# A change to a kernel

A Trainium2 kernel in raw Bass. Each change is traced through the code before it is run; then its result is given, and at the end why.

## The inputs

From the reference program:

~~~python
D_MODEL = 1024
BATCH = 1
SEQ = 512
DEPTH = 2
F32 = jnp.float32
NORM_EPS = 1e-6
ROPE_THETA = 10000.0
HEAD_DIM = 64
ATTN_BLOCK = 128
A_HEADS = 8
A_KV_HEADS = 2
IDX_HEADS = 8
IDX_DIM = 64
A_TOPK_MAX = 256
B_WIDTH = 512
B_GROUP = 16
B_GROUPS = B_WIDTH // B_GROUP
B_STATE = 64
C_HEADS = 8
C_KV_HEADS = 2
CMP_LEN = 32
CMP_STRIDE = 16
CMP_HIDDEN = 256
SLC_LEN = 64
SLC_TOPN = 16
WIN = 512
C_BLOCK = 64
FORCE_SCORE = 1e9
D_HEADS = 4
D_KDIM = 64
D_VDIM = 128
GATE_RANK = 16
GATE_TAU = 16.0
GLA_CHUNK = 32
PEER_HEADS = 8
PEER_KEYS = 128
PEER_EXPERTS = PEER_KEYS * PEER_KEYS
PEER_QDIM = 256
PEER_TOPK = 16
PEER_BLOCK = 128
MIX_WIDTH = A_HEADS * HEAD_DIM + B_WIDTH
EVEN_COLS = (A_HEADS * HEAD_DIM, A_KV_HEADS * HEAD_DIM, A_KV_HEADS * HEAD_DIM,
             IDX_HEADS * IDX_DIM, IDX_DIM, IDX_HEADS, B_WIDTH)
kernel_name = 'hybrid_dsa_s5_nsa_gla_peer'
~~~

The reference program's inputs, by name, type and shape:

~~~text
x: float32 [1, 512, 1024]
l0_mix_norm: float32 [1024]
l0_w_in: float32 [1024, 1864]
l0_a_q_gain: float32 [64]
l0_a_k_gain: float32 [64]
l0_s5_log_dt: float32 [32]
l0_s5_a_re: float32 [32, 64]
l0_s5_a_im: float32 [32, 64]
l0_s5_b_re: float32 [32, 64, 16]
l0_s5_b_im: float32 [32, 64, 16]
l0_s5_c_re: float32 [32, 16, 64]
l0_s5_c_im: float32 [32, 16, 64]
l0_s5_d: float32 [32, 16]
l0_s5_w_glu: float32 [512, 512]
l0_s5_b_glu: float32 [512]
l0_w_out: float32 [1024, 1024]
l0_ffn_norm: float32 [1024]
l0_peer_wq: float32 [1024, 2048]
l0_peer_subkeys: float32 [8, 2, 128, 128]
l0_peer_u: float32 [16384, 1024]
l0_peer_v: float32 [16384, 1024]
l1_mix_norm: float32 [1024]
l1_w_in: float32 [1024, 2856]
l1_c_q_gain: float32 [64]
l1_c_k_gain: float32 [64]
l1_nsa_cmp_pos: float32 [32, 64]
l1_nsa_k_w1: float32 [2048, 256]
l1_nsa_k_w2: float32 [256, 64]
l1_nsa_v_w1: float32 [2048, 256]
l1_nsa_v_w2: float32 [256, 64]
l1_gla_w_gate: float32 [16, 256]
l1_gla_b_gate: float32 [256]
l1_gla_o_gain: float32 [128]
l1_w_out: float32 [1024, 1024]
l1_ffn_norm: float32 [1024]
l1_peer_wq: float32 [1024, 2048]
l1_peer_subkeys: float32 [8, 2, 128, 128]
l1_peer_u: float32 [16384, 1024]
l1_peer_v: float32 [16384, 1024]
~~~

## The kernel

This version passes the check below. Parts that the changes do not touch are left out, as marked.

~~~python
from contextlib import ExitStack
import numpy as np
import concourse.bass as bass
from concourse import mybir
F32 = mybir.dt.float32
F32R = mybir.dt.float32r
U32 = mybir.dt.uint32
ALU = mybir.AluOpType
ACT = mybir.ActivationFunctionType
AX = mybir.AxisListType
ds = bass.ds
P = 128
D = 1024
KD = D // P
SEQ = 512
NT = SEQ // P
HD = 64
# ... lines 18 to 20 left out
TAKEN = -3e38
LEAD = 1
S5_G, S5_C, S5_P = 32, 16, 64
S5_L = 8
S5_NC = SEQ // S5_L
S5_GP = S5_G // 2
WIDTH_B = S5_G * S5_C
L0_COLS = dict(q=(0, 512), k=(512, 128), v=(640, 128), iq=(768, 512), ik=(1280, 64), iw=(1344, 8), u=(1352, 512))
# ... lines 29 to 31 left out
L0_WIDTH = 1352
L1_WIDTH = 2856
TOPK_ATT = 128
CMP_LEN, CMP_STRIDE, CMP_HID = 32, 16, 256
NCMP = (SEQ - CMP_LEN) // CMP_STRIDE + 1
GLA_H, GLA_K, GLA_V, GLA_C = 4, 64, 128, 32
GLA_N = SEQ // GLA_C
PEER_H, PEER_K, PEER_TOP = 8, 128, 16
NLIST = 2 * PEER_H
PART_T = 64
# ... lines 42 to 54 stand in the diff
        return [self.stack.enter_context(self.nc.psum_tensor(f"{self.tag}_{name}{i}", [P, 512], F32))
                for i in range(n)]
    def sem(self, name):
        Tiles.opened.append(self.nc.alloc_semaphore(f"{self.tag}_{name}"))
        return Tiles.opened[-1]
    def sems(self, name, n):
        return [self.sem(f"{name}{i}") for i in range(n)]
    def lead(self, name, by=LEAD):
        sem = self.sem(name)
        self.nc.sync.sem_inc(sem, by)
        return sem
# ... lines 66 to 72 stand in the diff
    Tiles.opened.clear()
    nc.all_engine_barrier()
class Chain:
    def __init__(self, eng, sem):
        self.eng, self.sem, self.n, self.off = eng, sem, 0, 0
    def put(self, ins):
        self.n += 1
        ins.then_inc(self.sem, 1)
    def link(self, ins):
        self.put(ins)
# ... lines 83 to 88 left out
class Consts:
    def __init__(self, nc, t, tables):
        self.loaded = t.stack.enter_context(nc.semaphore("constants_loaded"))
        self.n = 16 * len(tables)
        self.tile, self.src = {}, tables
        for name, ap in tables.items():
            self.tile[name] = t.sb(name, list(ap.shape))
# ... lines 96 to 108 left out
def load_all(nc, t, c, x_in, x):
    x_loaded = t.sem("x_loaded")
    with nc.Block() as block:
        @block.sync
        def _(sp):
            sp.dma_start(x[:], x_in.rearrange("(t p) d -> p t d", p=P)).then_inc(x_loaded, 16)
            for name, ap in c.src.items():
                sp.dma_start(c[name][:], ap).then_inc(c.loaded, 16)
            sp.wait_ge(x_loaded, 16)
            sp.wait_ge(c.loaded, c.n)
# ... lines 119 to 125 left out
def normed_transpose(nc, c, tag, x, gain_dram, hT):
    with Tiles(nc, tag) as t:
# ... lines 128 to 130 left out
        bank = t.banks("turned", 4)
        gain_in, ms_ready, root_ready = t.sem("gain_in"), t.sem("ms_ready"), t.sem("root_ready")
        dve, turned, taken, normed = t.sem("dve"), t.sem("turned"), t.sems("taken", 4), t.sem("normed")
        high = t.sem("high")
        block = t.block()
        @block.sync
        def _(sp):
            sp.dma_start(gain[:], gain_dram.partition_broadcast(P)).then_inc(gain_in, 16)
        @block.vector
        def _(v):
# ... lines 141 to 151 left out
            for k in range(KD):
                v.wait_ge(high, k + 1)
                v.tensor_tensor(hT[1][:, k, :], bank[k % 4][:], hT[0][:, k, :].bitcast(F32),
                                ALU.subtract).then_inc(taken[k % 4], 1)
        @block.scalar
        def _(act):
            act.wait_ge(ms_ready, 1)
            act.activation(root[:], ms[:], ACT.Sqrt).then_inc(root_ready, 1)
            for k in range(KD):
                act.wait_ge(turned, k + 1)
                act.copy(hT[0][:, k, :], bank[k % 4][:]).then_inc(high, 1)
        @block.tensor
        def _(pe):
            c.there(pe)
            pe.wait_ge(normed, NT)
            for k in range(KD):
                if k >= 4:
                    pe.wait_ge(taken[k % 4], k // 4)
# ... lines 170 to 181 stand in the diff
        w_in, high, low = t.sems("w_in", 2), t.sems("high", 2), t.leads("low", 2)
        ready, taken = t.leads("ready", 2), t.leads("taken", 2)
        block = t.block()
        @block.sync
        def _(sp):
            with sp.Fori(0, trips) as i:
                for s in range(2):
                    sp.wait_ge(low[s], LEAD + i)
                    sp.dma_start(raw[s][:], w_view[:, :, ds((i * 2 + s) * step, step)]).then_inc(w_in[s], 16)
        @block.scalar
        def _(act):
            with act.Fori(0, trips) as i:
                for s in range(2):
                    act.wait_ge(w_in[s], i * 16 + 16)
                    act.wait_ge(ready[s], LEAD + i * NT)
                    act.copy(halves[s][0][:], raw[s][:]).then_inc(high[s], 1)
        @block.gpsimd
        def _(pool):
            with pool.Fori(0, trips) as i:
                for s in range(2):
                    pool.wait_ge(high[s], i + 1)
                    pool.tensor_tensor(halves[s][1][:], raw[s][:], halves[s][0][:].bitcast(F32),
                                       ALU.subtract).then_inc(low[s], 1)
        @block.tensor
        def _(pe):
            with pe.Fori(0, trips) as i:
                for s in range(2):
                    pe.wait_ge(low[s], LEAD + i + 1)
                    pe.wait_ge(taken[s], LEAD + i * NT)
                    for m in range(NT):
                        for k in range(kk):
                            mm = passes(pe, bank[s * 4 + m][:, 0:step], [h[:, k, m * P:(m + 1) * P] for h in lhsT],
                                        [h[:, k, :] for h in halves[s]], k == 0, k == kk - 1)
                        mm.then_inc(ready[s], 1)
        @block.vector
        def _(v):
            with v.Fori(0, trips) as i:
                for s in range(2):
                    for m in range(NT):
                        out = dst[:, m, ds((i * 2 + s) * step, step)]
                        v.wait_ge(ready[s], LEAD + i * NT + m + 1)
                        if add:
                            ins = v.tensor_tensor(out, bank[s * 4 + m][:, 0:step], out, ALU.add)
# ... lines 225 to 232 stand in the diff
        ms, root, r = [t.sb(n, [rows, nt, widest]) for n in ("ms", "root", "r")]
        gains = [g for _, g in jobs if g is not None]
        gain = t.sb("gain", [rows, max(len(gains), 1), HD])
        dve, ms_ready, root_ready, gain_in = t.sem("dve"), t.sem("ms_ready"), t.sem("root_ready"), t.sem("gain_in")
        block = t.block()
        @block.sync
        def _(sp):
            for n, g in enumerate(gains):
                sp.dma_start(gain[:, n, :], g.partition_broadcast(rows)).then_inc(gain_in, 16)
        @block.vector
        def _(v):
            ch = Chain(v, dve)
            n = 0
            for a, g in jobs:
# ... lines 247 to 260 left out
                cs, sn = [bc(m, 2, heads) for m in (cos, sin)]
# ... lines 262 to 267 left out
                ch.put(v.tensor_tensor(x1, a1, a2, ALU.subtract))
                ch.link(v.tensor_tensor(x2, b1, b2, ALU.add))
        @block.scalar
        def _(act):
            n = 0
            for a, g in jobs:
                if g is not None:
                    few = slice(0, a.shape[2])
                    n += 1
                    act.wait_ge(ms_ready, n)
                    act.activation(root[:, :, few], ms[:, :, few], ACT.Sqrt).then_inc(root_ready, 1)
def turn(nc, c, tag, blocks, zero=()):
    with Tiles(nc, tag) as t:
        bank = t.banks("turned", 4)
        turned, taken, high = t.sem("turned"), t.sems("taken", 4), t.sem("high")
        block = t.block()
        split = isinstance(blocks[0][0], tuple)
        @block.tensor
        def _(pe):
            c.there(pe)
            for n, (dst, srcs, rows) in enumerate(blocks):
                if n >= 4:
                    pe.wait_ge(taken[n % 4], n // 4)
# ... lines 291 to 300 left out
        def _(pool):
            for z in zero:
                pool.memset(z, 0.0)
        @block.vector
        def _(v):
            for n, (dst, _, _) in enumerate(blocks):
                if split:
                    v.wait_ge(high, n + 1)
                    v.tensor_tensor(dst[1], turned_block(n), dst[0].bitcast(F32),
                                    ALU.subtract).then_inc(taken[n % 4], 1)
                elif n % 2 == 0:
                    v.wait_ge(turned, n + 1)
                    v.tensor_copy(dst, turned_block(n)).then_inc(taken[n % 4], 1)
        @block.scalar
        def _(act):
            for n, (dst, _, _) in enumerate(blocks):
                if split:
                    act.wait_ge(turned, n + 1)
                    act.copy(dst[0], turned_block(n)).then_inc(high, 1)
                elif n % 2 == 1:
                    act.wait_ge(turned, n + 1)
                    act.copy(dst, turned_block(n)).then_inc(taken[n % 4], 1)
def index_scores(nc, c, tag, iq, iw, ikT, score):
    with Tiles(nc, tag) as t:
# ... lines 325 to 328 left out
        bank = t.banks("s", NT - 1)
        q_staged, q_turned, q_there = t.sem("q_staged"), t.lead("q_turned"), t.sem("q_there")
        s_ready, rel_ready, rel_used, cleared = t.lead("s_ready"), t.lead("rel_ready"), t.lead("rel_used"), t.sem("clr")
        block = t.block()
        M = NT - 1
        @block.gpsimd
        def _(pool):
            pool.memset(score[:], 0.0).then_inc(cleared, 1)
            pool.memset(staged[:], 0.0).then_inc(cleared, 1)
            pool.wait_ge(cleared, 2)
            with pool.Fori(0, NH) as h:
                pool.wait_ge(q_turned, LEAD + h)
                pool.tensor_copy(staged[:, :, 0:HD], iq[:, :, ds(h * HD, HD)]).then_inc(q_staged, 1)
# ... lines 342 to 356 left out
        def _(act):
            with act.Fori(0, NH) as h:
                act.wait_ge(q_turned, LEAD + h + 1)
                act.wait_ge(s_ready, LEAD + h * M)
                act.copy(qT[:], bank_q[:]).then_inc(q_there, 1)
                for m in range(1, NT):
                    act.wait_ge(s_ready, LEAD + h * M + m)
                    act.wait_ge(rel_used, LEAD + h * M)
                    act.activation(rel[m - 1][:], bank[m - 1][:, 0:(m + 1) * P], ACT.Relu,
                                   scale=HD ** -0.5).then_inc(rel_ready, 1)
        @block.vector
        def _(v):
            v.wait_ge(cleared, 2)
            with v.Fori(0, NH) as h:
                for m in range(1, NT):
                    s = score[:, m, 0:(m + 1) * P]
                    v.wait_ge(rel_ready, LEAD + h * M + m)
                    v.wait_ge(rel_used, LEAD + h * M)
                    v.scalar_tensor_tensor(out=s, in0=rel[m - 1][:], scalar=iw[:, m, ds(h, 1)], in1=s,
                                           op0=ALU.mult, op1=ALU.add).then_inc(rel_used, 1)
# ... lines 377 to 380 left out
        block = t.block()
# ... lines 382 to 408 left out
        block = t.block()
        @block.vector
        def _(v):
            ch = Chain(v, dve)
            c.there(v)
            ch.link(v.memset(bias[:], 0.0))
            for m in range(NT):
                ch.link(v.tensor_copy(bias[:, m, m * P:(m + 1) * P], c["causal"][:]))
def attention(nc, c, tag, qT, kT, vals, bias, out, gate=None, add=False):
    with Tiles(nc, tag) as t:
# ... lines 419 to 428 left out
        block = t.block()
# ... lines 430 to 437 left out
        def _(pe):
# ... lines 439 to 456 left out
            def step(r, g, then):
# ... lines 458 to 471 left out
            trips(pe, step)
        @block.scalar
        def _(act):
            def place(r, g):
                act.wait_ge(s_ready, (r * 2 + g + 1) * NT)
                act.copy(q[g][:], qT[:, ds(r + g * TRIPS, 1), :].rearrange("p a n -> p (a n)")).then_inc(q_there, 1)
            def step(r, g, then):
# ... lines 479 to 485 left out
            trips(act, step)
        @block.vector
        def _(v):
# ... lines 489 to 499 left out
            def output(r, g, m):
                o = out[:, m, ds((r + g * TRIPS) * HD, HD)]
                v.wait_ge(o_ready, (r * 2 + g) * NT + m + 1)
                if add:
                    ins = v.scalar_tensor_tensor(out=o, in0=bank_o[m % 2][:, 0:HD], scalar=rden[:, m:m + 1],
                                                 in1=o, op0=ALU.mult, op1=ALU.add)
                else:
                    ins = v.tensor_scalar(o, bank_o[m % 2][:, 0:HD], rden[:, m:m + 1], None, ALU.mult)
                ins.then_inc(o_taken[m % 2], 1)
            def step(r, g, then):
# ... lines 510 to 527 left out
                output(r, g, NT - 1)
            for m in range(NT):
                add_bias(0, 0, m)
            per = 2 if gate is None else 3
            with v.Fori(0, TRIPS - 1) as r:
                ch.enter(r, 2 * per)
                step(r, 0, (r, 1))
                step(r, 1, (r + 1, 0))
# ... lines 536 to 546 stand in the diff
        bank = t.banks("out", 4)
        bank_t = t.banks("t", 4)
        w_in, high, low = t.sems("w_in", 2), t.sem("high"), t.sem("low")
        ready, taken, turned = t.sem("ready"), t.sem("taken"), t.sem("turned")
        early_moved, moved = t.sem("early_moved"), t.sem("moved")
        block = t.block()
        @block.sync
        def _(sp):
            for s in range(2):
                sp.dma_start(raw[s][:], w_view[:, :, s * STEP:(s + 1) * STEP]).then_inc(w_in[s], 16)
        @block.gpsimd
        def _(pool):
            for s in range(2):
                pool.wait_ge(high, s + 1)
                pool.tensor_tensor(halves[s][1][:], raw[s][:], halves[s][0][:].bitcast(F32),
                                   ALU.subtract).then_inc(low, 1)
        @block.tensor
        def _(pe):
            for s in range(2):
                pe.wait_ge(low, s + 1)
                if s:
                    pe.wait_ge(taken, PAIRS)
                for l in range(PAIRS):
                    for k in range(KD):
                        mm = passes(pe, bank[l][:, 0:STEP],
                                    [h[:, k, l:SEQ:PAIRS] for h in hT],
                                    [h[:, k, :] for h in halves[s]], k == 0, k == KD - 1)
                    mm.then_inc(ready, 1)
            c.there(pe)
            pe.wait_ge(taken, 2 * PAIRS)
            for g in range(S5_G):
                b = g // 4 % 4
                if g % 4 == 0 and g >= 16:
                    pe.wait_ge(moved, g // 4 - 3)
                mm = pe.transpose(bank_t[b][0:64, (g % 4) * P:(g % 4 + 1) * P],
                                  u_sb[:, g, :, :].rearrange("p l c -> p (l c)"), c["ident"][:])
                if g % 4 == 3:
                    mm.then_inc(turned, 1)
        @block.scalar
        def _(act):
# ... lines 587 to 609 stand in the diff
            t.sb(n, [P, S5_GP]) for n in ("dt", "dlr", "mag", "th", "nn", "red", "half", "sin_t", "sin_h", "cos_t",
# ... lines 611 to 617 stand in the diff
        every = {**raw, **raw3}
        @block.sync
        def _(sp):
            for n, tile in every.items():
                sp.dma_start(tile[:], ins[n]).then_inc(loaded, 16)
        @block.scalar
        def _(act):
            act.wait_ge(loaded, 16 * len(every))
            act.activation(dt[:], raw["log_dt"][:], ACT.Exp).then_inc(act_out, 1)
            act.wait_ge(act_in, 1)
            act.activation(mag[:], dlr[:], ACT.Exp).then_inc(act_out, 1)
            act.wait_ge(act_in, 2)
            act.activation(sin_t[:], red[:], ACT.Sin).then_inc(act_out, 1)
            act.activation(sin_h[:], half[:], ACT.Sin).then_inc(act_out, 1)
        @block.vector
        def _(v):
            ch = Chain(v, dve)
            def tt(out, a, b, op):
                ch.link(v.tensor_tensor(out, a, b, op))
# ... lines 637 to 640 left out
            tt(th[:], dt[:], li, ALU.mult)
# ... lines 642 to 655 left out
            tt(cos_t[:], sin_h[:], sin_h[:], ALU.mult)
# ... lines 657 to 662 left out
            for l in range(2, S5_L + 1):
# ... lines 664 to 667 left out
                ch.put(v.tensor_tensor(pr[:, :, l], u1[:], u2[:], ALU.subtract))
                ch.link(v.tensor_tensor(pi[:, :, l], fr[:], fi[:], ALU.add))
            tt(u1[:], lr, lr, ALU.mult)
            tt(u2[:], li, li, ALU.mult)
            tt(den[:], u1[:], u2[:], ALU.add)
            ch.link(v.reciprocal(den[:], den[:]))
            ch.link(v.tensor_scalar(nn[:], ar, -1.0, None, ALU.add))
            tt(u1[:], nn[:], lr, ALU.mult)
            tt(u2[:], ai, li, ALU.mult)
            tt(fr[:], u1[:], u2[:], ALU.add)
            tt(fr[:], fr[:], den[:], ALU.mult)
            tt(u1[:], ai, lr, ALU.mult)
            tt(u2[:], nn[:], li, ALU.mult)
            tt(fi[:], u1[:], u2[:], ALU.subtract)
            tt(fi[:], fi[:], den[:], ALU.mult)
            br, bi = raw3["b_re"][:], raw3["b_im"][:]
            frb, fib = bc(fr[:], 2, S5_C), bc(fi[:], 2, S5_C)
            tt(bb[:, 0], frb, br, ALU.mult)
            tt(t3[:], fib, bi, ALU.mult)
            tt(bb[:, 0], bb[:, 0], t3[:], ALU.subtract)
            tt(bb[:, 1], frb, bi, ALU.mult)
            tt(t3[:], fib, br, ALU.mult)
            tt(bb[:, 1], bb[:, 1], t3[:], ALU.add)
            for n, part in enumerate((cos_t, sin_t, mag)):
                ch.put(v.tensor_copy(step[:, n, :], part[:]))
            for l in range(S5_L):
                ch.put(v.tensor_copy(qr[:, :, l], pr[:, :, S5_L - 1 - l]))
                ch.put(v.tensor_copy(qi[:, :, l], pi[:, :, S5_L - 1 - l]))
            v.wait_ge(dve, ch.n)
            sh = [P, S5_GP, S5_L, S5_C]
            qrb, qib = bc(qr[:], 3, S5_C), bc(qi[:], 3, S5_C)
            bbr, bbi = bc(bb[:, 0], 2, S5_L), bc(bb[:, 1], 2, S5_L)
            tl = tmp[:, :, 0:S5_L, :]
            tt(vr[:], qrb, bbr, ALU.mult)
            tt(tl, qib, bbi, ALU.mult)
            tt(vr[:], vr[:], tl, ALU.subtract)
            tt(vi[:], qrb, bbi, ALU.mult)
            tt(tl, qib, bbr, ALU.mult)
            tt(vi[:], vi[:], tl, ALU.add)
# ... lines 707 to 717 stand in the diff
    with Tiles(nc, tag) as t:
        toep = t.sb("toep", [P, S5_G, LC])
        prod = t.sb("prod", [P, 4, S5_GP, S5_NC])
        kern = prod[0:S5_C].rearrange("p a g m -> p (a g m)").rearrange("p (g n) -> p g n", n=LC)
        skip, dd = t.sb("skip", [S5_C, S5_G]), t.sb("dd", [S5_C, S5_G, S5_C])
        xs = t.sb("xs", [P, 2, S5_GP, S5_NC])
        st = t.sb("st", [P, 2, S5_GP, S5_NC + 1])
        rot, pw = t.sb("rot", [P, 2, S5_GP, S5_NC]), t.sb("pw", [P, 2, S5_GP, 7])
        rho, decay = t.sb("rho", [P, S5_GP, 1]), t.sb("decay", [P, S5_GP, S5_NC])
        zs = t.sb("zs", [P, 2, S5_GP, S5_NC])
        u1, u2 = t.sb("u1", [P, S5_GP, 1]), t.sb("u2", [P, S5_GP, 1])
        bank = t.banks("b", 8)
# ... lines 730 to 732 left out
        block = t.block()
        @block.gpsimd
        def _(pool):
            pool.memset(toep[:], 0.0).then_inc(cleared, 1)
        @block.sync
        def _(sp):
            sp.dma_start(skip[:], ins["d_skip"]).then_inc(skip_in, 16)
            sp.wait_ge(cleared, 1)
            sp.wait_ge(k_there, 1)
            for l in range(S5_L):
                sp.dma_start(toep[l * S5_C:(l + 1) * S5_C, :, l * S5_C:LC],
                             kern[:, :, 0:LC - l * S5_C]).then_inc(toep_in, 16)
        @block.tensor
        def _(pe):
            for g in range(S5_G):
                lo, gp = 64 * (g % 2), g // 2
                out = bank[4 * (g % 2) + gp // 4][0:S5_C, (gp % 4) * LC:(gp % 4 + 1) * LC]
                pe.matmul(out, bb[lo:lo + 64, 0, gp, :], car[lo:lo + 64, gp, 0:S5_L, :], start=True, stop=False)
                mm = pe.matmul(out, bb[lo:lo + 64, 1, gp, :], cai[lo:lo + 64, gp, 0:S5_L, :], start=False, stop=True)
            mm.then_inc(k_ready, 1)
            pe.wait_ge(k_there, 1)
            for g in range(S5_G):
                lo, gp = 64 * (g % 2), g // 2
                for ri in range(2):
                    out = bank[2 * ri + gp // 8][lo:lo + 64, (gp % 8) * S5_NC:(gp % 8 + 1) * S5_NC]
                    mm = pe.matmul(out, vT[:, ri, gp, lo:lo + 64], U[:, g, :], start=True, stop=True)
            mm.then_inc(x_ready, 1)
            pe.wait_ge(toep_in, 16 * S5_L)
            pe.wait_ge(scanned, 2)
            for g in range(S5_G):
                lo, gp = 64 * (g % 2), g // 2
                out = bank[4 * (g % 2) + gp // 4][0:S5_NC, (gp % 4) * LC:(gp % 4 + 1) * LC]
                pe.matmul(out, U[:, g, :], toep[:, g, :], start=True, stop=False)
                pe.matmul(out, st[lo:lo + 64, 0, gp, 0:S5_NC], car[lo:lo + 64, gp, 1:S5_L + 1, :], start=False,
                          stop=False)
                mm = pe.matmul(out, st[lo:lo + 64, 1, gp, 0:S5_NC], cai[lo:lo + 64, gp, 1:S5_L + 1, :], start=False,
# ... lines 769 to 772 left out
        def _(v):
            ch = Chain(v, dve)
            def rotate(out, a, b, back):
# ... lines 776 to 781 left out
                ch.put(v.tensor_tensor(out[0], p[0], p[1], ALU.add if back else ALU.subtract))
                ch.link(v.tensor_tensor(out[1], p[2], p[3], ALU.subtract if back else ALU.add))
# ... lines 784 to 791 left out
            ch.put(v.tensor_copy(rho[:], step[:, 2, :].unsqueeze(2)))
            for n in range(2):
                ch.put(v.tensor_copy(angle[n], step[:, n, :].unsqueeze(2)))
# ... lines 795 to 806 left out
            for b in range(6):
                k = 2 ** b
                rotate([rot[:, n, :, k:2 * k] for n in range(2)], [rot[:, n, :, 0:k] for n in range(2)],
                       [pw[:, n, :, b:b + 1].broadcast_to([P, S5_GP, k]) for n in range(2)], False)
            ch.link(v.tensor_copy(decay[:], rho[:].broadcast_to([P, S5_GP, S5_NC])))
            ch.link(v.memset(decay[:, :, 0:1], 0.0))
            v.wait_ge(k_ready, 1)
            for b in range(8):
                ch.put(v.tensor_copy(kern[:, 8 * (b % 4) + b // 4:8 * (b % 4) + 8:2, :],
                                     bank[b][0:S5_C, :].rearrange("p (g n) -> p g n", g=4)))
# ... lines 817 to 819 left out
            ch.link(v.tensor_tensor(dd[:], bc(c["ident"][0:S5_C, 0:S5_C], 1, S5_G), bc(skip[:], 2, S5_C), ALU.mult))
            v.tensor_tensor(kern[:, :, 0:S5_C], kern[:, :, 0:S5_C], dd[:], ALU.add).then_inc(k_there, 1)
            ch.put(v.memset(st[:], 0.0))
# ... lines 823 to 828 left out
            v.wait_ge(toep_in, 16 * S5_L)
# ... lines 830 to 840 left out
            for n, op in enumerate((ALU.subtract, ALU.add)):
                v.tensor_tensor(st[:, n, :, 1:S5_NC + 1], prod[:, 2 * n], prod[:, 2 * n + 1],
                                op).then_inc(scanned, 1)
        @block.scalar
        def _(act):
            y_view = y_sb[:].rearrange("p l (g c) -> p g l c", c=S5_C)
            for n in range(8):
                quad, par = n // 2, n % 2
                act.wait_ge(y_ready, n + 1)
                act.activation(y_view[:, 8 * quad + par:8 * quad + 8:2],
                               bank[4 * par + quad][0:S5_NC, :].rearrange("p (g l c) -> p g l c", g=4, l=S5_L),
                               ACT.Gelu_apprx_tanh)
def glu(nc, c, tag, yT, w, b, oT):
    K = WIDTH_B // P
    with Tiles(nc, tag) as t:
        wb, bias, sg = t.sb("w", [P, K, WIDTH_B]), t.sb("bias", [P, K]), t.sb("sg", [P, K, SEQ])
        gated, high = t.sem("gated"), t.sem("high")
        bank = t.banks("z", K)
        loaded, z_ready, sg_ready = t.sem("loaded"), t.sem("z_ready"), t.sem("sg_ready")
        block = t.block()
        @block.sync
        def _(sp):
            sp.dma_start(wb[:], w.rearrange("(k p) n -> p k n", p=P)).then_inc(loaded, 16)
            sp.dma_start(bias[:], b).then_inc(loaded, 16)
        @block.tensor
        def _(pe):
            pe.wait_ge(loaded, 32)
            for f in range(K):
                for k in range(K):
                    mm = pe.matmul(bank[f][:], wb[:, k, f * P:(f + 1) * P], yT[:, k, :], start=k == 0, stop=k == K - 1)
                mm.then_inc(z_ready, 1)
        @block.scalar
        def _(act):
            act.wait_ge(loaded, 32)
            for f in range(K):
                act.wait_ge(z_ready, f + 1)
                act.activation(sg[:, f, :], bank[f][:], ACT.Sigmoid, bias=bias[:, f:f + 1]).then_inc(sg_ready, 1)
            for f in range(K):
                act.wait_ge(gated, f + 1)
                act.copy(oT[0][:, f, :], sg[:, f, :]).then_inc(high, 1)
        @block.vector
        def _(v):
            for f in range(K):
                v.wait_ge(sg_ready, f + 1)
                v.tensor_tensor(sg[:, f, :], yT[:, f, :], sg[:, f, :], ALU.mult).then_inc(gated, 1)
            for f in range(K):
                v.wait_ge(high, f + 1)
                v.tensor_tensor(oT[1][:, f, :], sg[:, f, :], oT[0][:, f, :].bitcast(F32), ALU.subtract)
def halves(t, name, shape):
    return [t.sb(f"{name}{half}", shape, F32R) for half in "hl"]
def layer0_mixer(nc, c, x, a):
# ... lines 892 to 925 stand in the diff
            o_a = t.sb("o", [P, NT, SEQ])
            q, k, ik = cols("q"), cols("k"), cols("ik")
            turn(nc, c, "tk", [(kT[0:HD, g, :], [k[:, m, g * HD:(g + 1) * HD] for m in range(NT)], HD)
                               for g in range(2)] + [(ikT[0:HD, :], [ik[:, m, :] for m in range(NT)], HD)] +
                 [(qT[0:HD, h, :], [q[:, m, h * HD:(h + 1) * HD] for m in range(NT)], HD) for h in range(NH)],
                 zero=[kT[HD:P], ikT[HD:P], qT[HD:P]])
            scale_small(nc, c, "iw", iw, cols("iw"), 8 ** -0.5)
            index_scores(nc, c, "ix", cols("iq"), iw, ikT, score)
            select_keys(nc, c, "se", score, bias)
            attention(nc, c, "at", qT, kT, cols("v"), bias, o_a)
            turn(nc, c, "to", [(tuple(o[:, f, :] for o in oT), [o_a[:, m, f * P:(f + 1) * P] for m in range(NT)], P)
                               for f in range(4)])
        project(nc, c, "po", oT, a["l0_w_out"], D, D // 4, x, add=True)
def scale_small(nc, c, tag, out, src, by):
    with Tiles(nc, tag) as t:
        block = t.block()
        @block.vector
        def _(v):
            v.tensor_scalar(out[:], src, by, None, ALU.mult)
def compress(nc, c, tag, cols, a, kcT, vc):
    NB, L = 32, CMP_LEN
    with Tiles(nc, tag) as t:
# ... lines 948 to 954 left out
        srcs = [cols(n) for n in ("kc", "vc")]
# ... lines 956 to 964 left out
            def _(sp):
                sp.dma_start(posT[:], a["l1_nsa_cmp_pos"]).then_inc(small_in, 16)
                for n, name in enumerate(("l1_nsa_k_w2", "l1_nsa_v_w2")):
                    sp.dma_start(w2[n][:], a[name].rearrange("(m p) d -> p m d", p=P)).then_inc(small_in, 16)
                for n, name in enumerate(("l1_nsa_k_w1", "l1_nsa_v_w1")):
                    if n:
                        sp.wait_ge(h_ready, 1)
                    sp.dma_start(w1[:], a[name].rearrange("(l d) h -> d l h", d=HD)).then_inc(w1_in, 16)
            @block.gpsimd
            def _(pool):
                for n in range(2):
                    pool.memset(blk[n][:], 0.0).then_inc(cleared, 1)
# ... lines 977 to 1012 left out
            def _(act):
                for n in range(2):
                    act.wait_ge(h_ready, n + 1)
                    for m in range(2):
                        act.activation(hid[:, n, m, :], bank[2 * n + m][:, 0:2 * NB],
                                       ACT.Gelu_apprx_tanh).then_inc(h_there, 1)
        prepare_heads(nc, c, tag + "p", [(kc[:], a["l1_c_k_gain"])], c["ccos"][:], c["csin"][:])
        turn(nc, c, tag + "u", [(kcT[0:HD].rearrange("p g n -> p (g n)"), [kc[:, 0, 0, :]], HD)], zero=[kcT[HD:P]])
def compressed_attention(nc, c, tag, qT, kcT, vc, out, gate):
    NB, SAME = 32, NH // 2
    with Tiles(nc, tag) as t:
# ... lines 1024 to 1031 left out
        block = t.block()
        @block.gpsimd
        def _(pool):
            pool.memset(vals[:], 0.0).then_inc(cleared, 1)
# ... lines 1036 to 1060 left out
        def _(act):
            act.wait_ge(cleared, 1)
            for g in range(2):
                for r in range(SAME):
                    act.copy(vals[r * NB:(r + 1) * NB, g, r * HD:(r + 1) * HD], vc[:, g, :]).then_inc(placed, 1)
# ... lines 1066 to 1068 left out
            for g in range(2):
                act.wait_ge(t_ready, g + 1)
                act.copy(pT[g][:], bank_t[g][:]).then_inc(pT_there, 1)
        @block.vector
        def _(v):
# ... lines 1074 to 1076 left out
            for g in range(2):
# ... lines 1078 to 1082 left out
                v.tensor_tensor(sm[g][:], sm[g][:], mx[g][:].broadcast_to(full), ALU.subtract).then_inc(m_ready, 1)
# ... lines 1084 to 1099 left out
def gla_decays(nc, c, tag, cols, a, qd, ki, kd, dec, la):
    W = GLA_H * GLA_K
    with Tiles(nc, tag) as t:
        lowT, wg, bg = t.sb("lowT", [16, SEQ]), t.sb("wg", [16, W]), t.sb("bg", [P, W])
        lg, e1 = t.sb("lg", [P, NT, W]), t.sb("e1", [P, NT, W])
        bank = t.banks("b", 8)
# ... lines 1106 to 1109 left out
        block = t.block()
        low, gq, gk = cols("glow"), cols("gq"), cols("gk")
        @block.sync
        def _(sp):
            sp.dma_start(wg[:], a["l1_gla_w_gate"]).then_inc(loaded, 16)
            sp.dma_start(bg[:], a["l1_gla_b_gate"].partition_broadcast(P)).then_inc(loaded, 16)
# ... lines 1116 to 1137 left out
        def _(act):
            act.wait_ge(turned, 1)
            act.copy(lowT[:], bank[0][0:16, :]).then_inc(low_there, 1)
# ... lines 1141 to 1170 left out
def gla_mix(nc, c, tag, gv, qdT, kiT, kd, dec, o):
    C4 = P // GLA_C
    with Tiles(nc, tag) as t:
# ... lines 1174 to 1178 left out
        block = t.block()
        @block.gpsimd
        def _(pool):
            pool.memset(att[:], 0.0).then_inc(cleared, 1)
            pool.memset(state[:, 0], 0.0).then_inc(cleared, 1)
# ... lines 1184 to 1216 left out
        def _(v):
# ... lines 1218 to 1220 left out
            for m in range(NT):
                v.wait_ge(a_ready, m + 1)
                for h in range(GLA_H):
                    ins = v.copy_predicated(att[:, m, h, :], c["upto"][:].bitcast(U32), bank_a[m % 2][:, h * P:(h + 1) * P])
                ins.then_inc(a_there, 1)
                for n in range(C4):
                    at = m * C4 + n
                    v.wait_ge(u_ready, at + 1)
                    for h in range(GLA_H):
                        ins = v.scalar_tensor_tensor(out=state[:, at + 1, h, :], in0=state[:, at, h, :],
# ... lines 1231 to 1233 left out
                    ins.then_inc(u_there, 1)
                    v.wait_ge(u_there, at + 1)
        @block.scalar
        def _(act):
            for m in range(NT):
                act.wait_ge(o_ready, m + 1)
                act.copy(o[:, m, :], bank_o[m % 2][:]).then_inc(o_taken, 1)
# ... lines 1241 to 1246 left out
        block = t.block()
# ... lines 1248 to 1250 left out
        def _(sp):
            sp.dma_start(gb[:], gain.partition_broadcast(P)).then_inc(gain_in, 16)
        @block.scalar
        def _(act):
            act.activation(sg[:], gr, ACT.Sigmoid).then_inc(sg_ready, 1)
            act.wait_ge(ms_ready, 1)
            act.activation(root[:], ms[:], ACT.Sqrt).then_inc(root_ready, 1)
# ... lines 1258 to 1272 left out
        block = t.block()
        @block.scalar
        def _(act):
            act.activation(gates[:], src.rearrange("p m (h b) -> p m b h", b=3), ACT.Sigmoid)
def layer1_mixer(nc, c, x, a):
    with Tiles(nc, "l1in") as inner:
        qkv = inner.sb("qkv", [P, NT, L1_WIDTH])
        with Tiles(nc, "l1h") as t:
            hT = halves(t, "hT", [P, KD, SEQ])
            normed_transpose(nc, c, "n1", x, a["l1_mix_norm"], hT)
            project(nc, c, "p1", hT, a["l1_w_in"], L1_WIDTH, L1_WIDTH // 6, qkv)
        oT = halves(inner, "oT", [P, KD, SEQ])
        def cols(name, heads=None):
            o, n = L1_COLS[name]
            v = qkv[:, :, o:o + n]
            return v.rearrange("p t (h d) -> p t h d", h=heads) if heads else v
# ... lines 1289 to 1322 left out
def retrieve(nc, c, tag, xs, wq, subkeysT, gates, rows, cols, uT, hmat):
    with Tiles(nc, tag) as t:
# ... lines 1325 to 1350 left out
        block = t.block()
# ... lines 1352 to 1402 left out
        def _(pool):
            def columns(h):
                for s in range(2):
                    pool.wait_ge(high[s], h + 1)
                    pool.tensor_tensor(wb[s][1][:], raw[s][:], wb[s][0][:].bitcast(F32),
                                       ALU.subtract).then_inc(low[s], 1)
            def head(h, more):
                for q in range(4):
                    b = q % 2
                    pool.wait_ge(u_high[b], used(h, q) + 1)
                    pool.tensor_tensor(u_half[b][1][:], u_raw[b][:], u_half[b][0][:].bitcast(F32),
                                       ALU.subtract).then_inc(u_low[b], 1)
# ... lines 1415 to 1418 left out
        def _(act):
            def columns(h):
                for s in range(2):
                    act.wait_ge(wq_in[s], h * 16 + 16)
                    act.wait_ge(q_ready[s], LEAD + h)
                    act.copy(wb[s][0][:], raw[s][:]).then_inc(high[s], 1)
            def split(h, q):
# ... lines 1426 to 1428 left out
                act.copy(u_half[b][0][:], u_raw[b][:]).then_inc(u_high[b], 1)
# ... lines 1430 to 1437 left out
            def head(h, more):
                split(h, 0)
                split(h, 1)
                for s in range(2):
                    act.wait_ge(q_ready[s], LEAD + h + 1)
                    act.wait_ge(s_ready[s], LEAD + h)
                    act.copy(qT[s][:], bank_q[s][:]).then_inc(q_there[s], 1)
# ... lines 1445 to 1456 left out
        def _(v):
# ... lines 1458 to 1462 left out
            def best16(src, spare, values, indices, done=None):
# ... lines 1464 to 1468 left out
                for m in range(NT):
                    ins = v.match_replace(spare(m), values[:, m, 0:8], src(m), TAKEN)
                    if m < NT - 1 or done is None:
                        ch.put(ins)
                    else:
                        ins.then_inc(done[0], 1)
# ... lines 1475 to 1510 left out
            v.tensor_tensor(g4, g4, peak[:].broadcast_to(full), ALU.subtract).then_inc(e_ready, 1)
# ... lines 1512 to 1515 left out
def spread_gates(nc, c, tag, gT, rT, cT, gmat, xs, uT, hmat):
    FEW, GROUPS = 4, 4
    STEP = FEW * GROUPS
    trips = PART_T // STEP
    with Tiles(nc, tag) as t:
        wide = [t.sb(f"wide{s}", [P, PEER_K, PART_T]) for s in range(2)]
        left, right = [[t.sb(f"{n}{g}", [P, FEW, P]) for g in range(GROUPS)] for n in ("left", "right")]
        bank = t.banks("g", GROUPS)
        made, gated, spread, taken, stored = [
# ... lines 1525 to 1530 left out
        block = t.block()
        EARLY = SEQ // STEP
        def walk(eng, body, before=lambda *now: None, after=lambda *now: None):
# ... lines 1534 to 1545 left out
        def _(v):
# ... lines 1547 to 1552 left out
            def split(n, part, j, used, b):
# ... lines 1554 to 1557 left out
                v.tensor_tensor(u_half[b][1][:], u_raw[j][:], u_half[b][0][:].bitcast(F32),
                                ALU.subtract).then_inc(u_low[b], 1)
            walk(v, body, before=split)
        @block.gpsimd
        def _(pool):
            def body(tok, at, n, o, s, g):
                pool.wait_ge(made[g], LEAD + n * 2 + 1)
                pool.tensor_tensor(left[g][:], left[g][:], bc(gT[:, ds(tok, FEW)], 2, P),
                                   ALU.mult).then_inc(gated[g], 1)
            walk(pool, body)
        @block.tensor
        def _(pe):
            def body(tok, at, n, o, s, g):
                pe.wait_ge(gated[g], LEAD + n + 1)
                pe.wait_ge(made[g], LEAD + n * 2 + 2)
                pe.wait_ge(taken[g], LEAD + n)
# ... lines 1574 to 1586 left out
        def _(act):
            def body(tok, at, n, o, s, g):
                act.wait_ge(spread[g], LEAD + n + 1)
                act.wait_ge(stored[s], LEAD + o * 16)
                act.copy(wide[s][:, :, ds(at, FEW)],
                         bank[g][:].rearrange("p (q b) -> p b q", q=FEW)).then_inc(taken[g], 1)
                if at == PART_T - FEW:
                    for k in range(GROUPS):
                        act.wait_ge(taken[k], LEAD + n + 1)
# ... lines 1596 to 1619 left out
class Set:
    def __init__(self, n, quad, j):
        self.n, self.quad, self.j = n, quad, j
        self.early, self.order, self.place = j % 2 == 1, quad * 2 + j % 4 // 2, j // 2 % 2
# ... lines 1624 to 1627 left out
def all_experts(nc, c, tag, xs, uT, v_tab, gmat, hmat, x):
# ... lines 1629 to 1633 left out
    with Tiles(nc, tag) as t:
# ... lines 1635 to 1648 left out
        block = t.block()
# ... lines 1650 to 1673 left out
        def _(pool):
            pool.memset(y[:], 0.0).then_inc(cleared, 1)
# ... lines 1676 to 1723 left out
        def _(act):
            def split_u(s):
# ... lines 1726 to 1728 left out
                act.copy(u_half[s.place][0][:], u_raw[s.place][:]).then_inc(uh_made, 1)
            def hidden(s):
# ... lines 1731 to 1741 left out
                act.copy(p_half[s.j][0][:], prod[s.j % 2][:]).then_inc(ph_made, 1)
            def behind(s):
                act.wait_ge(v_in[s.j % PART], s.quad * 16 + 16)
                act.wait_ge(y_ready, OUTS + s.quad * OUTS)
                act.copy(v_half[s.j % PART][0][:], v_raw[s.j % PART][:]).then_inc(vh_made, 1)
# ... lines 1747 to 1750 left out
        def _(v):
            def low(halves, raw, n, made, done):
                v.wait_ge(made, n + 1)
                v.tensor_tensor(halves[1][:], raw[:], halves[0][:].bitcast(F32), ALU.subtract).then_inc(done, 1)
# ... lines 1755 to 1797 left out
        block = t.block()
        @block.sync
        def _(sp):
            sp.dma_start(out.rearrange("(t p) d -> p t d", p=P), x[:]).then_inc(stored, 16)
            sp.wait_ge(stored, 16)
# ... lines 1803 to 1815 left out
def host_tables():
# ... lines 1817 to 1822 left out
    cos, sin = rope(np.arange(SEQ))
# ... lines 1824 to 1833 left out
        "cos": tiles(cos), "sin": tiles(sin),
# ... lines 1835 to 1878 left out
~~~

## The check

Each version is built for the chip and then run in the instruction-level simulator with its race detector on. The run must end, and the outputs must be finite and agree with the reference within bounds. A version can fail by a data race, a semaphore race, a deadlock, NaN or inf, wrong values, a read of memory that it has not written, or a refusal by the build. The simulator fills memory that was never written with NaN and refuses most reads of bytes that still belong to an earlier tile.

## Change 1, to the kernel above

~~~diff
--- before.py
+++ after.py
@@ -42,13 +42,16 @@
 PARTS = SEQ // PART_T
 class Tiles:
     opened = []
-    def __init__(self, nc, tag):
-        self.nc, self.tag, self.stack = nc, tag, ExitStack()
+    def __init__(self, nc, tag, shared=None):
+        self.nc, self.tag, self.shared = nc, tag, shared
+        self.stack = shared.stack if shared else ExitStack()
+        self.running = None
     def __enter__(self):
-        self.stack.__enter__()
+        if not self.shared:
+            self.stack.__enter__()
         return self
     def __exit__(self, *a):
-        return self.stack.__exit__(*a)
+        return None if self.shared else self.stack.__exit__(*a)
     def sb(self, name, shape, dt=F32):
         return self.stack.enter_context(self.nc.sbuf_tensor(f"{self.tag}_{name}", shape, dt))
     def banks(self, name, n=1):
@@ -66,7 +69,10 @@
     def leads(self, name, n):
         return [self.lead(f"{name}{i}") for i in range(n)]
     def block(self):
-        return self.stack.enter_context(self.nc.Block())
+        if self.shared:
+            return self.shared.running
+        self.running = self.stack.enter_context(self.nc.Block())
+        return self.running
 def end_half(nc):
     nc.all_engine_barrier()
     nc.clear_and_free_semaphores(Tiles.opened)
@@ -170,12 +176,12 @@
                 for i in range(NT):
                     mm = pe.transpose(bank[k % 4][:, i * P:(i + 1) * P], xn[:, i, k * P:(k + 1) * P], c["ident"][:])
                 mm.then_inc(turned, 1)
-def project(nc, c, tag, lhsT, w, width, step, dst, add=False):
+def project(nc, c, tag, lhsT, w, width, step, dst, add=False, shared=None):
     w_view = w.rearrange("(k p) n -> p k n", p=P)
     kk = w_view.shape[1]
     trips = width // (2 * step)
     assert trips * 2 * step == width
-    with Tiles(nc, tag) as t:
+    with Tiles(nc, tag, shared) as t:
         raw = [t.sb(f"raw{s}", [P, kk, step]) for s in range(2)]
         halves = [[t.sb(f"w{s}{half}", [P, kk, step], F32R) for half in "hl"] for s in range(2)]
         bank = t.banks("out", 8)
@@ -225,8 +231,8 @@
                         else:
                             ins = v.tensor_copy(out, bank[s * 4 + m][:, 0:step])
                         ins.then_inc(taken[s], 1)
-def prepare_heads(nc, c, tag, jobs, cos, sin):
-    with Tiles(nc, tag) as t:
+def prepare_heads(nc, c, tag, jobs, cos, sin, shared=None):
+    with Tiles(nc, tag, shared) as t:
         rows, nt = jobs[0][0].shape[0], jobs[0][0].shape[1]
         widest = max(a.shape[2] for a, _ in jobs)
         ta, tb = t.sb("ta", [rows, nt, widest, HD]), t.sb("tb", [rows, nt, widest, HD])
@@ -536,11 +542,11 @@
             ch.leave(TRIPS - 1)
             step(TRIPS - 1, 0, (TRIPS - 1, 1))
             step(TRIPS - 1, 1, None)
-def s5_inputs(nc, c, tag, hT, w, U):
+def s5_inputs(nc, c, tag, hT, w, U, shared=None):
     off = L0_COLS["u"][0]
     w_view = w.rearrange("(k p) n -> p k n", p=P)[:, :, off:off + WIDTH_B]
     PAIRS, STEP, HALF = S5_L // 2, WIDTH_B // 2, S5_G // 2
-    with Tiles(nc, tag) as t:
+    with Tiles(nc, tag, shared) as t:
         raw = [t.sb(f"raw{s}", [P, KD, STEP]) for s in range(2)]
         halves = [[t.sb(f"w{s}{half}", [P, KD, STEP], F32R) for half in "hl"] for s in range(2)]
         u_sb = t.sb("u", [P, S5_G, PAIRS, S5_C])
@@ -587,23 +593,23 @@
             for s in range(2):
                 act.wait_ge(w_in[s], 16)
                 act.copy(halves[s][0][:], raw[s][:]).then_inc(high, 1)
+            for s in range(2):
+                for l in range(PAIRS):
+                    act.wait_ge(ready, s * PAIRS + l + 1)
+                    act.copy(u_sb[:, s * HALF:(s + 1) * HALF, l, :],
+                             bank[l][:, 0:STEP].rearrange("p (g c) -> p g c", c=S5_C)).then_inc(taken, 1)
             for n in range(S5_G // 4):
                 act.wait_ge(early_moved, n + 1)
                 src = bank_t[n % 4][0:64, :].rearrange("p (g n q) -> p g n q", g=4, q=2)
                 act.copy(U[64:128, 4 * n:4 * n + 4, :], src[:, :, :, 1]).then_inc(moved, 1)
         @block.vector
         def _(v):
-            for s in range(2):
-                for l in range(PAIRS):
-                    v.wait_ge(ready, s * PAIRS + l + 1)
-                    v.tensor_copy(u_sb[:, s * HALF:(s + 1) * HALF, l, :],
-                                  bank[l][:, 0:STEP].rearrange("p (g c) -> p g c", c=S5_C)).then_inc(taken, 1)
             for n in range(S5_G // 4):
                 v.wait_ge(turned, n + 1)
                 src = bank_t[n % 4][0:64, :].rearrange("p (g n q) -> p g n q", g=4, q=2)
                 v.tensor_copy(U[0:64, 4 * n:4 * n + 4, :], src[:, :, :, 0]).then_inc(early_moved, 1)
-def s5_tables(nc, c, tag, ins, vr, vi, car, cai, step, bb):
-    with Tiles(nc, tag) as t:
+def s5_tables(nc, c, tag, ins, vr, vi, car, cai, step, bb, tmp, shared=None):
+    with Tiles(nc, tag, shared) as t:
         raw = {n: t.sb(n, [P, S5_GP]) for n in ("log_dt", "a_re", "a_im")}
         raw3 = {n: t.sb(n, [P, S5_GP, S5_C]) for n in ("b_re", "b_im", "c_re", "c_im")}
         dt, dlr, mag, th, nn, red, half, sin_t, sin_h, cos_t, den, u1, u2, fr, fi = [
@@ -611,7 +617,6 @@
                                           "den", "u1", "u2", "fr", "fi")]
         pr, pi = t.sb("pr", [P, S5_GP, S5_L + 1]), t.sb("pi", [P, S5_GP, S5_L + 1])
         qr, qi = t.sb("qr", [P, S5_GP, S5_L]), t.sb("qi", [P, S5_GP, S5_L])
-        tmp = t.sb("tmp", [P, S5_GP, S5_L + 1, S5_C])
         t3 = t.sb("t3", [P, S5_GP, S5_C])
         loaded, dve, act_in, act_out = t.sem("loaded"), t.sem("dve"), t.sem("act_in"), t.sem("act_out")
         block = t.block()
@@ -707,11 +712,11 @@
             prb, pib = bc(pr[:], 3, S5_C), bc(pi[:], 3, S5_C)
             cr, ci = bc(raw3["c_re"][:], 2, S5_L + 1), bc(raw3["c_im"][:], 2, S5_L + 1)
             tt(car[:], prb, cr, ALU.mult)
-            tt(tmp[:], pib, ci, ALU.mult)
-            tt(car[:], car[:], tmp[:], ALU.subtract)
+            tt(tmp, pib, ci, ALU.mult)
+            tt(car[:], car[:], tmp, ALU.subtract)
             tt(cai[:], pib, cr, ALU.mult)
-            tt(tmp[:], prb, ci, ALU.mult)
-            tt(cai[:], cai[:], tmp[:], ALU.add)
+            tt(tmp, prb, ci, ALU.mult)
+            tt(cai[:], cai[:], tmp, ALU.add)
             ch.link(v.tensor_scalar(cai[:], cai[:], -1.0, None, ALU.mult))
 def s5_scan(nc, c, tag, ins, U, vT, car, cai, step, bb, y_sb):
     LC = S5_L * S5_C
@@ -892,34 +897,39 @@
     with Tiles(nc, "l0in") as inner:
         qkv = inner.sb("qkv", [P, NT, L0_WIDTH])
         U = inner.sb("U", [P, S5_G, S5_NC])
-        with Tiles(nc, "l0h") as t:
-            hT = halves(t, "hT", [P, KD, SEQ])
-            normed_transpose(nc, c, "n0", x, a["l0_mix_norm"], hT)
-            project(nc, c, "p0", hT, a["l0_w_in"][:, 0:L0_WIDTH], L0_WIDTH, L0_WIDTH // 4, qkv)
-            s5_inputs(nc, c, "u0", hT, a["l0_w_in"], U)
-        oT = halves(inner, "oT", [P, KD, SEQ])
+        hT = oT = halves(inner, "hT", [P, KD, SEQ])
         def cols(name, heads=None):
             o, n = L0_COLS[name]
             v = qkv[:, :, o:o + n]
             return v.rearrange("p t (h d) -> p t h d", h=heads) if heads else v
         with Tiles(nc, "l0s") as t:
-            vT = t.sb("vT", [P, 2, S5_GP, P])
             car, cai = [t.sb(n, [P, S5_GP, S5_L + 1, S5_C]) for n in ("car", "cai")]
             step, bb = t.sb("step", [P, 3, S5_GP]), t.sb("bb", [P, 2, S5_GP, S5_C])
-            y_sb = t.sb("y", [S5_NC, S5_L, WIDTH_B])
+            vT = t.sb("vT", [P, 2, S5_GP, P])
             with Tiles(nc, "l0v") as tv:
                 vr, vi = [tv.sb(n, [P, S5_GP, S5_L, S5_C]) for n in ("vr", "vi")]
-                s5_tables(nc, c, "st", a, vr, vi, car, cai, step, bb)
+                normed_transpose(nc, c, "n0", x, a["l0_mix_norm"], hT)
+                tmp = vT[:].rearrange("p r g n -> p (r g n)")[:, 0:S5_GP * (S5_L + 1) * S5_C]\
+                    .rearrange("p (g l c) -> p g l c", g=S5_GP, c=S5_C)
+                with Tiles(nc, "l0p") as both:
+                    both.block()
+                    s5_tables(nc, c, "st", a, vr, vi, car, cai, step, bb, tmp, shared=both)
+                    project(nc, c, "p0", hT, a["l0_w_in"][:, 0:L0_WIDTH], L0_WIDTH, L0_WIDTH // 4, qkv, shared=both)
+                with Tiles(nc, "l0q") as both:
+                    both.block()
+                    prepare_heads(nc, c, "ph", [(cols("k", 2), a["l0_a_k_gain"]), (cols("q", 8), a["l0_a_q_gain"]),
+                                                (cols("iq", 8), None), (cols("ik", 1), None)],
+                                  c["cos"][:], c["sin"][:], shared=both)
+                    s5_inputs(nc, c, "u0", hT, a["l0_w_in"], U, shared=both)
                 turn(nc, c, "tu", [(vT[:, ri, 4 * b:4 * b + 4, :].rearrange("p g n -> p (g n)"),
                                     [s[:, gp, :, :].rearrange("p l c -> p (l c)") for gp in range(4 * b, 4 * b + 4)], P)
                                    for ri, s in enumerate((vr, vi)) for b in range(4)])
+            y_sb = t.sb("y", [S5_NC, S5_L, WIDTH_B])
             s5_scan(nc, c, "sc", a, U, vT, car, cai, step, bb, y_sb)
             yT = t.sb("yT", [P, 4, SEQ])
             turn(nc, c, "ty", [(yT[:, f, :].rearrange("p (n l) -> p l n", l=S5_L),
                                 [y_sb[:, l, f * P:(f + 1) * P] for l in range(S5_L)], P) for f in range(4)])
             glu(nc, c, "gl", yT, a["l0_s5_w_glu"], a["b_glu"], [o[:, 4:8, :] for o in oT])
-        prepare_heads(nc, c, "ph", [(cols("q", 8), a["l0_a_q_gain"]), (cols("k", 2), a["l0_a_k_gain"]),
-                                    (cols("iq", 8), None), (cols("ik", 1), None)], c["cos"][:], c["sin"][:])
         with Tiles(nc, "l0a") as t:
             qT, kT, ikT = t.sb("qT", [P, NH, SEQ]), t.sb("kT", [P, 2, SEQ]), t.sb("ikT", [P, SEQ])
             score, bias, iw = t.sb("score", [P, NT, SEQ]), t.sb("bias", [P, NT, SEQ]), t.sb("iw", [P, NT, 8])
~~~

### Trace

1. The hunks in order.
 - `Tiles` takes `shared`: it borrows `shared.stack`, skips enter and exit, and `block()` returns `shared.running`.
 - `project`, `prepare_heads`, `s5_inputs` and `s5_tables` take `shared`.
 - In `s5_inputs`, the bank-to-`u_sb` copies and the `taken` increments move from vector to scalar.
 - `s5_tables` loses its own tile `tmp` and takes an AP.
 - `layer0_mixer` makes `hT` and `oT` one pair and moves `y_sb` later. `tmp` becomes a view of `vT`. `s5_tables` is paired with `project` in "l0p", and `prepare_heads` with `s5_inputs` in "l0q". The k job now comes before q.

2. Borrowed stack. In "l0p", `both.block()` enters the block first and puts it in `both.running`. The helpers then allocate on `both.stack`. Their `__exit__` returns None, so the tiles of `s5_tables` stay allocated while `project` allocates, and the two sets are disjoint. At exit the tiles leave the stack before the Block does. Could that free bytes still in use? No new tile is allocated between those exits. The next allocation, "l0q" or "tu", follows the Block's exit. Names carry the tags st, p0, ph and u0, so none collide.

3. Leads. `self.nc.sync.sem_inc(sem, by)` for `low`, `ready` and `taken` now runs with the Block open. Can a wait miss it? All six increments precede project's SP body in program text. SP needs `low[s] >= 1` for trip 0, met by its own earlier increment. Its DMA gives `w_in` 16, ACT needs `ready >= 1`, and `high`, Pool `low` = 2 and PE `taken >= 1` follow. Every other engine's first wait is downstream of the SP DMA. How the builder places an instruction issued between two bodies of an open Block is not in the printed lines. Nothing printed puts it after the loop.

4. Engine order in "l0p". SP: table DMAs without waits, then leads, then the loop. ACT: `loaded`, Exp, `act_in` 1, Exp, `act_in` 2, two Sin, then project's copies. DVE: the table chain, then bank evacuation. Does project hold up the tables? The tables need only SP's first DMAs, ACT and DVE, all placed first on their queues, so they finish. PE fills banks s*4+m for trip 0: `ready[0]` goes 1 to 5 and `ready[1]` likewise. It then waits `taken >= 5`. DVE arrives late and brings `taken[0]` to 5. The middle trip i=1 behaves alike. `trips` = 1352/676 = 2, so i=1 is also last. No cycle.

5. Data in "l0p". The tables write vr, vi, car, cai, step, bb and the `tmp` view. Project reads `hT`, finished in the earlier block of `normed_transpose`, and writes qkv. There is no overlap. `tmp` covers 16*9*16 = 2304 of vT's 2*16*128 = 4096 elements per partition, contiguous. Its view is [P,16,9,16], and `tmp[:, :, 0:S5_L, :]` works on an AP. All printed `tmp[:]` uses are changed. Both writer and reader are DVE, through `tt` links. vT is next written by turn "tu", in a later block, over all of ri 0..1 and gp 0..15 before the scan reads it.

6. PSUM. The tables have no banks and project has 8 of step 338, under 512. In "l0q", `prepare_heads` has none and `s5_inputs` has 4+4 = 8. `normed_transpose` and `turn` use 4 in their own scopes. This fits.

7. `s5_inputs` on ACT. ACT order: wait `w_in`, two `high` copies, then 8 bank copies, then the U copies. Is there a cycle? Pool makes `low` 1 and 2 from `high`. PE s=0 gives `ready` 1..4, ACT gives `taken` 4, PE s=1 waits `taken >= 4` and gives `ready` 5..8, and ACT gives `taken` 8. PE then transposes. Group 0 gives `turned` 1, DVE `early_moved` 1, ACT `moved` 1. At g=16 PE wants `moved >= 1`, and at g=28 `moved >= 4`. DVE and ACT read a bank_t bank in sequence through `early_moved`. Each PE rewrite waits for ACT's read, which follows DVE's. ACT's copy is 4-byte PSUM to SBUF, legal, and `u_sb[:, s*16:(s+1)*16, l, :]` matches 256 columns as 16 by 16.

8. Pairing in "l0q". ACT first serves `ms_ready` 1 and 2, with Sqrt, before any `w_in` work. DVE supplies both from `prepare_heads`, first on its queue, and never needs `s5_inputs` there. DVE's `turned` waits come after. No cycle. Heads touch q, k, iq and ik in qkv and read cos and sin; `s5_inputs` touches hT, its own tiles and U. Disjoint.

9. Job order. Gains are built by iterating `jobs`, so k's gain has n=0 and q's n=1. `few` is 0:2, then 0:8. ACT's loop runs over the same list with the same count, so the pairing holds. The DVE lines 247 to 260 are left out and unchanged. iq and ik have None and need no root. The columns are finished by project in the earlier block.

10. Alias `hT = oT`. Does `glu` overwrite a live hT? The last hT reader is `s5_inputs` in "l0q". `glu` writes 4:8, "to" writes 0:4, and "po" reads 0:8. All are later blocks, and shape and F32R dtype are the same.

11. Space in bytes per partition. Shared: x 16384, qkv 21632, U 8192, hT 32768, car+cai 18432, step 192, bb 2048, vT 16384, vr+vi 16384, giving 132416. "l0q" adds ta+tb 16384, ms, root, r 384 and gain 512 = 17280, then raw 16384, halves 32768 and u 8192 = 57344, total 207040. "l0p" adds 64896 for project and about 7.5 KB of tables, near 204900. The Trainium skill's SBUF page gives about 208 KiB, leaving about 5,800 for the constants. The former scan peak was 116032 for shared tiles without vr and vi, plus y 16384 and scan tiles 73024 = 205440 and the same constants. The growth is 1600 bytes. Constants such as ident and causal are 512 each; the full table list is left out, so this margin cannot be closed exactly.

12. Moved `y_sb`. It is allocated after vr and vi are released, and after turn "tu" has read them. Its bytes reuse theirs. The scan writes y through Gelu for all 32 groups before "ty" reads it. Scan reads of U and step come after both pair blocks.

13. Weighing. No race, missing wait or unwritten read appears. The riskiest new access is `tmp` inside vT, closed by DVE's own chain and by the block ending before "tu". What remains is the tight "l0q" space and the leads issued inside an open Block. The forecast is a pass, with a build refusal as the main alternative.

Verdict before the run: it passes the check (chance of passing: 80 in 100).

### Result

The version deadlocked.

~~~text
DeadlockException: Deadlock detected!
simulate(): machine quiescent with 7 timeline(s) still parked — deadlock:
  Core 0: SP waits for PL, PL waits for ACT, ACT waits for SP.
  The program has branches, so an instruction said to be still to come may never run.
  Core 0: SP is stuck at I-15654 (FusedRegOps, just before kernel.py:196): p0_low0 (Sem121) is 0 and must be >= 1. PL I-453 (TensorTensor, kernel.py:209) would add 1, but PL is stuck at it.
  Core 0: PL is stuck at I-453 (TensorTensor, kernel.py:209): p0_high0 (Sem119) is 0 and must be >= 1. ACT I-437 (TensorCopy, kernel.py:203) would add 1, but comes 1 instruction after I-15657, where ACT is stuck.
  Core 0: ACT is stuck at I-15657 (FusedRegOps, just before kernel.py:203): p0_w_in0 (Sem117) is 0 and must be >= 16. SP I-409 (DMACopy, kernel.py:196) would add 16, but comes 1 instruction after I-15654, where SP is stuck.
  Core 0: DVE is stuck at I-15662 (FusedRegOps, just before kernel.py:232): p0_ready0 (Sem123) is 0 and must be >= 2. PE I-496 (Matmult, kernel.py:114) would add 1, but comes 24 instructions after I-15660, where PE is stuck; 3 more instructions would add to it.
  Core 0: PE is stuck at I-15660 (FusedRegOps, just before kernel.py:112): p0_low0 (Sem121) is 0 and must be >= 2. PL I-453 (TensorTensor, kernel.py:209) would add 1, but PL is stuck at it.
~~~

## Trying a fix

The message shows `p0_low0` at 0 where SP needs 1. At trip 0 that count must come from the `LEAD` increment; PL's `TensorTensor` supplies a later one and itself waits on `p0_high0`, ACT on `p0_w_in0`, and SP's DMA closes the ring. DVE and PE are only downstream. Change 1 calls `both.block()` before `project`, so `t.leads` runs `self.nc.sync.sem_inc(sem, by)` with the Block open but outside any engine body. The zero shows that this increment does not run before SP's loop; likely it is placed outside the bodies. Step 3 weighed this and took the opposite view. A repair must put all six increments on SP's path inside the Block, ahead of the loop. `lead` is the one place serving `low`, `ready` and `taken`; no other shared helper prints a lead.

~~~diff
--- before.py
+++ after.py
@@ -65,5 +65,10 @@
     def lead(self, name, by=LEAD):
         sem = self.sem(name)
-        self.nc.sync.sem_inc(sem, by)
+        if self.shared:
+            @self.shared.running.sync
+            def _(sp):
+                sp.sem_inc(sem, by)
+        else:
+            self.nc.sync.sem_inc(sem, by)
         return sem
     def leads(self, name, n):
~~~

Six small SP bodies now stand between the table DMAs and the projection loop, so `low`, `ready` and `taken` reach 1 before SP's first wait. Every PE, Pool and DVE increment on them follows that SP DMA, so the counts stay ordered. Space and semaphore counts do not change. The open risks are several SP bodies in one Block, of which two already ran in sequence, and a fault in "l0q" that the deadlock hid. A pass is likely. Chance of passing: 86 in 100.

The patched version passed the check.

The run confirms that the place where a shared `lead` issued its increment was the fault and that several SP bodies in one Block build and run in order; the patched version was not run on a chip. The patch cures the fault: both pairings, the moved copies and the `hT` alias stay, and only the way a shared `lead` issues its increment changes. It adds no wait. The increments did not have to stand inside the Block, as the paragraph before the patch says: issued before `both.block()`, as `project` issued them before its own Block until change 1, they would also precede the loop. "l0q" hid no second fault, though no hunk was tested alone.

## Why change 1 failed

The deciding rule is how the builder places an instruction issued on `nc.sync` while a Block is open and outside every `@block.sync` body: it does not run ahead of the SP bodies. The deadlock and the repair show this. Before the change, `project` made its leads ahead of `t.block()`. In the program as built, no seed reaches `low[0]` before SP's wait, so a chip would be expected to hang too (not run).

The trace in hindsight. Step 3 went wrong. It asked the right question, then closed with "Nothing printed puts it after the loop." It took program text as SP's execution order while admitting that the placement was unknown. The printed code held the warning: engine work inside a Block is registered through functions such as those under `@block.sync`, the printed `lead` uses `nc.sync` directly, and `block = t.block()` follows the leads in `project`. "l0p" reverses that order.

Step 4 inherits the error. It says "SP: table DMAs without waits, then leads, then the loop" and lets `ready[0]` go "1 to 5", but the run left it at 0. Its conclusion "No cycle" is refuted for that version; it describes the patched version.

Step 11 has a smaller slip. The table tiles come to 8448 bytes (192 + 4096 + 960 + 1152 + 1024 + 1024), not about 7.5 KB, so "l0p" totals 205760. That stays below the 207040 of "l0q", whose sum recounts correctly. Step 13 named the leads as a remaining risk, yet made a build refusal the main alternative to a pass.

To carry over. When a change opens a Block before calling helpers that used to run ahead of it, list each instruction they issue directly on an engine, seed increments above all. Check that each is either issued before the Block opens or registered in an engine body, so that it runs without depending on the wait that needs it.
